# A change to a kernel

A Trainium2 kernel in raw Bass. Each change is traced through the code before it is run; then its result is given, and at the end why.

## The inputs

From the reference program:

~~~python
D_MODEL = 1024
BATCH = 1
SEQ = 512
DEPTH = 1
D_MIX = D_MODEL
RET_HEADS = 4
RET_WIDTH = D_MIX // 2
RET_HEAD_DIM = RET_WIDTH // RET_HEADS
RET_CHUNK = 128
ROPE_BASE = 10000.0
SGU_GROUPS = 4
SGU_WIDTH = D_MIX - RET_WIDTH
SGU_GROUP_DIM = SGU_WIDTH // SGU_GROUPS
SGU_CHUNK = 128
IN_COLS = 4 * RET_WIDTH + 2 * SGU_WIDTH
N_EXPERT_GROUPS = 4
EXPERTS_PER_GROUP = 8
TOP_K = 2
EXPERT_FF = D_MODEL // 4
ROUTER_BIAS_SCALE = 0.01
EPS = 1e-6
kernel_name = 'hybrid_retention_sgu_hmoe_block'
_drawn_inputs = setup_inputs
def setup_inputs(seed: int = 0) -> dict:
    key = jax.random.key(seed)
    ks = jax.random.split(key, 17)
    G, E, F = N_EXPERT_GROUPS, EXPERTS_PER_GROUP, EXPERT_FF
    nrm = jax.random.normal
    return {
        'x': nrm(ks[0], (BATCH, SEQ, D_MODEL), jnp.float32),
        'positions': jnp.broadcast_to(jnp.arange(SEQ, dtype=jnp.int32), (BATCH, SEQ)),
        'norm_mix_gain': 1.0 + 0.02 * nrm(ks[1], (DEPTH, D_MODEL), jnp.float32),
        'w_in': nrm(ks[2], (DEPTH, D_MODEL, IN_COLS), jnp.float32) * D_MODEL ** -0.5,
        'ret_gn_gain': 1.0 + 0.02 * nrm(ks[3], (DEPTH, RET_WIDTH), jnp.float32),
        'sgu_norm_gain': 1.0 + 0.02 * nrm(ks[4], (DEPTH, SGU_WIDTH), jnp.float32),
        'sgu_w': nrm(ks[5], (DEPTH, SGU_GROUPS, SGU_CHUNK, SGU_CHUNK), jnp.float32) * SGU_CHUNK ** -0.5,
        'sgu_b': 1.0 + 0.1 * nrm(ks[6], (DEPTH, SGU_GROUPS, SGU_CHUNK), jnp.float32),
        'w_out': nrm(ks[7], (DEPTH, D_MIX, D_MODEL), jnp.float32) * D_MIX ** -0.5,
        'norm_ffn_gain': 1.0 + 0.02 * nrm(ks[8], (DEPTH, D_MODEL), jnp.float32),
        'w_router_group': nrm(ks[9], (DEPTH, D_MODEL, G), jnp.float32) * D_MODEL ** -0.5,
        'b_router_group': ROUTER_BIAS_SCALE * nrm(ks[10], (DEPTH, G), jnp.float32),
        'w_router_expert': nrm(ks[11], (DEPTH, G, D_MODEL, E), jnp.float32) * D_MODEL ** -0.5,
        'b_router_expert': ROUTER_BIAS_SCALE * nrm(ks[12], (DEPTH, G, E), jnp.float32),
        'w_expert_gate_up': nrm(ks[13], (DEPTH, G, E, D_MODEL, F), jnp.float32) * D_MODEL ** -0.5,
        'w_expert_up': nrm(ks[14], (DEPTH, G, E, D_MODEL, F), jnp.float32) * D_MODEL ** -0.5,
        'w_expert_down': nrm(ks[15], (DEPTH, G, E, F, D_MODEL), jnp.float32) * F ** -0.5,
        'final_norm_gain': 1.0 + 0.02 * nrm(ks[16], (D_MODEL,), jnp.float32),
    }
def setup_inputs(seed=0):
    import zlib
    import numpy as np
    out = dict(_drawn_inputs(seed))
    spreads = {}
    factors = {'ret_gn_gain': 8.933,
     'sgu_norm_gain': 11.403,
     'b_router_group': 11.735,
     'b_router_expert': 18.801,
     'final_norm_gain': 8.176,
     'norm_ffn_gain': 2.748}
    for name, (base, spread) in spreads.items():
        noise = np.random.default_rng([zlib.crc32(name.encode()), seed]).standard_normal(out[name].shape)
        drawn = base * np.exp(spread * noise) if base else spread * noise
        out[name] = __import__('jax').numpy.asarray(drawn.astype(out[name].dtype))
    for name, factor in factors.items():
        out[name] = (out[name] * factor).astype(out[name].dtype)
    return out
~~~

## The kernel

This version passes the check below. Parts that the changes do not touch are left out, as marked.

~~~python
from contextlib import ExitStack
import numpy as np
import concourse.bass as bass
from concourse import mybir
P = 128
F32 = mybir.dt.float32
F32R = mybir.dt.float32r
F16 = mybir.dt.float16
I32 = mybir.dt.int32
U32 = mybir.dt.uint32
ALU = mybir.AluOpType
ACT = mybir.ActivationFunctionType
AX = mybir.AxisListType.X
D = 1024
S = 512
NT = S // P
ND = D // P
H = 4
DH = 128
HALF = DH // 2
R = H * DH
NB_IN = 6
NB = NB_IN + 2
G = 4
EPG = 8
NE = G * EPG
FF = 256
NF = FF // P
TOPK = 2
WIN = 64
RANKS = S
NWIN = RANKS // WIN
UNUSED = 2048
NPAIR = NE // 2
EPS = 1e-6
ROPE_BASE = 10000.0
NEG = -3.0e38
MAGIC = 1.5 * 2.0 ** 23
PI_BELOW = 3.1415925
TWO_PI = (6.28125, 4059 * 2.0 ** -21, 2 * np.pi - 6.28125 - 4059 * 2.0 ** -21)
RAW = 4
RING = 6
GP = RING // 2
NGROUP = NPAIR // GP
LAST = NPAIR - GP * (NGROUP - 1)
SMALL = 16 * 15
BLOCK_COL = [1, 0, 2, 5, 4, 3]
KB, QB, VB, VSB, UB, GB = range(6)
STEPS = [(b, k) for b in range(NB_IN) for k in range(ND)] + \
        [(NB_IN + c, k) for c in range(2) for k in (4, 5, 6, 7, 0, 1, 2, 3)]
NSTEP = len(STEPS)
C_ID, C_CAUSAL = 0, 128
C_QD, C_KD, C_CD, C_FREQ, C_I32, C_EPS = 256, 260, 264, 268, 332, 364
C_N = 368
H_BEFORE, H_ONES, H_PLACE, H_BASE, H_ROW = 0, 128, 256, 384, 416
H_N = H_ROW + TOPK * NT * 2
# ... lines 57 to 77 left out
class Banks:
    def __init__(self, banks, full, read):
        self.banks, self.full, self.read, self.order = banks, full, read, {}
    def add(self, item):
        self.order[item] = len(self.order)
    def turn(self, item):
        return self.order[item] % len(self.banks), self.order[item] // len(self.banks)
    def bank(self, item):
        return self.banks[self.turn(item)[0]]
    def filled(self, item):
        return self.full[self.turn(item)[0]]
    def done(self, item):
        return self.read[self.turn(item)[0]]
    def wait_free(self, eng, item):
        i, before = self.turn(item)
        if before:
            eng.wait_ge(self.read[i], before)
    def wait_full(self, eng, item):
        i, before = self.turn(item)
        eng.wait_ge(self.full[i], before + 1)
    def wait_read(self, eng, item):
        i, before = self.turn(item)
        eng.wait_ge(self.read[i], before + 1)
class Chain:
    def __init__(self, eng, sem):
        self.eng, self.sem, self.n = eng, sem, 0
    def __call__(self, ins):
        ins.then_inc(self.sem, 1)
        self.n += 1
    def settle(self):
        self.eng.wait_ge(self.sem, self.n)
INPUTS = ["x", "positions", "norm_mix_gain", "w_in", "ret_gn_gain", "sgu_norm_gain", "sgu_w", "sgu_b",
          "w_out", "norm_ffn_gain", "w_router_group", "b_router_group", "w_router_expert",
          "b_router_expert", "w_expert_gate_up", "w_expert_up", "w_expert_down", "final_norm_gain"]
def flat(ap):
    return ap.rearrange("p a b c -> p (a b c)")
def build(nc, A, out):
    ctx = ExitStack()
    with ctx:
        at = {"next": 0}
        base = (nc.sbuf_base + 63) // 64 * 64
        def place(name, shape, dt, offset):
            return nc.alloc_sbuf_tensor_at("sb_" + name, list(shape), dt, offset=base + offset)
        def sb(name, shape, dt=F32):
            size = int(np.prod(shape[1:])) * (2 if dt == F16 else 4)
            t = place(name, shape, dt, at["next"])
            at["next"] += (size + 31) // 32 * 32
            return t
        def psum(name):
            return ctx.enter_context(nc.psum_tensor("ps_" + name, [P, 512], F32))
        def sem(name):
            return ctx.enter_context(nc.semaphore(name))
        KiB = 1024
# ... lines 131 to 143 left out
        gnaggr = sb("gnaggr", [P, NT, H, 2])
        gnrs = sb("gnrs", [P, 2, NT, H])
        vss = sb("vss", [P, 3, NT, G])
        actT = sb("actT", [P, 2, NF, WIN])
        silu_g = sb("silu_g", [P, 2, NF, WIN])
        crowded = sb("crowded", [P, 1], I32)
        most = sb("most", [P, 1])
        gsub = sb("gsub", [P, NT, G])
# ... lines 152 to 167 left out
        pairs = sb("pairs", [P, NT, TOPK, NE], F16)
# ... lines 169 to 180 left out
        hx = place("hx", [P, NT, D], F32, arena + 4 * KiB)
        xsT = place("xsT", [P, ND, P], F32, arena + 4 * KiB)
        ysb = place("ysb", [P, D], F32, arena + 8 * KiB)
        at["next"] = arena + 24 * KiB
        ring = at["next"]
        slot_size = 24 * KiB
        wg = [place(f"wg{i}", [P, ND, FF], F32, ring + slot_size * i) for i in range(RING)]
        wu = [place(f"wu{i}", [P, ND, FF], F32, ring + slot_size * i + 8 * KiB) for i in range(RING)]
        wd = [place(f"wd{i}", [P, NF, D], F32, ring + slot_size * i + 16 * KiB) for i in range(RING)]
        rows = ring + slot_size
        krow = place("krow", [P, NT, H, DH], F32, rows)
        vrow = place("vrow", [P, NT, H, DH], F32, rows + 8 * KiB)
# ... lines 193 to 225 left out
        bk = [psum(f"bank{i}") for i in range(8)]
        hx_rows = nc.dram_tensor("hx_rows", [S, D], F32).ap()
        y_rows = nc.dram_tensor("y_rows", [TOPK * S, D], F32).ap()
# ... lines 229 to 270 left out
        s_xsT = sem("window_halves_ready")
        s_auxf = [sem(f"aux_bank_full{i}") for i in range(2)]
        s_auxr = [sem(f"aux_bank_read{i}") for i in range(2)]
        s_mainf = [sem(f"main_bank_full{i}") for i in range(6)]
        s_mainr = [sem(f"main_bank_read{i}") for i in range(6)]
        s_wgu = [sem(f"gate_up_weights_loaded{i}") for i in range(RING)]
        s_wd = [sem(f"down_weights_loaded{i}") for i in range(RING)]
        s_gu = sem("gate_up_done")
        s_silu = sem("silu_made")
        s_act = sem("activation_made")
        s_down = sem("down_done")
        s_yl = sem("expert_rows_left_half_made")
        s_yr = sem("expert_rows_right_half_made")
        s_yout = sem("expert_rows_stored")
        g_w = sem("general_weights_loaded")
# ... lines 286 to 291 left out
        g_xsT = sem("general_halves_ready")
        g_gu = sem("general_gate_up_done")
        g_silu = sem("general_silu_made")
        g_act = sem("general_activation_made")
        g_down = sem("general_down_done")
        g_yl = sem("general_rows_left_half_made")
        g_yr = sem("general_rows_right_half_made")
        g_yout = sem("general_rows_stored")
# ... lines 300 to 331 left out
        for _, item in beside:
            if item[0] not in ("logits", "ranks"):
                aux.add(item)
        def heads(bank):
            return bank[:, :].rearrange("p (h d) -> p h d", h=H)
        ident = const[:, C_ID:C_ID + P]
        causal = const[:, C_CAUSAL:C_CAUSAL + P]
        before = consth[:, H_BEFORE:H_BEFORE + P]
        ones = consth[:, H_ONES:H_ONES + P]
        def along(ap, n):
            return ap.unsqueeze(1).broadcast_to([P, n, ap.shape[1]])
        def spread(ap, n):
            return ap.unsqueeze(len(ap.shape)).broadcast_to([*ap.shape, n])
        w_gate = A["w_expert_gate_up"].rearrange("l g e (p k) f -> (l g e) p k f", p=P)
        w_up = A["w_expert_up"].rearrange("l g e (p k) f -> (l g e) p k f", p=P)
        w_down = A["w_expert_down"].rearrange("l g e (p j) n -> (l g e) p j n", p=P)
        def one(ap, e):
            return ap[bass.ds(e, 1)].squeeze(0) if not isinstance(e, int) else ap[e]
        block = ctx.enter_context(nc.Block())
        def at_least(eng, sem, i, mul, add):
            if isinstance(i, int):
                if mul * i + add > 0:
                    eng.wait_ge(sem, mul * i + add)
            else:
                eng.wait_ge(sem, i * mul + add)
        def group_loop(eng, group):
            group(0, GP)
            with eng.Fori(1, NGROUP - 1) as r:
                group(r, GP)
            group(NGROUP - 1, LAST)
        def comes(r, q):
            return not isinstance(r, int) or GP * r + q < NPAIR
        def if_crowded(eng):
            eng.wait_ge(s_crowd, 1)
            return eng.If(eng.value_load(crowded[0:1, 0:1], min_val=0, max_val=1) >= 1)
        def gate_up_bank(s):
            return bk[s % 2][:, 0:2 * NF * WIN].rearrange("p (c w) -> p c w", w=WIN)
        down_bank = [bk[2], bk[3]]
        ids_bank = bk[4]
        half_bank = [bk[6], bk[7]]
        def wait_step(eng, g):
            if g % ND == ND - 1:
                main.wait_full(eng, (STEPS[g][0], NT - 1))
            else:
                eng.wait_ge(s_step, g + 1 - g // ND)
        def tokens(t):
            return slice(t * P, (t + 1) * P)
        def half_rows(half):
            return slice(4 * half, 4 * half + 4)
        @block.sync
        def _(sp):
            for t in range(NT):
                sp.dma_start(x[:, t, :], A["x"][0, tokens(t), :]).then_inc(s_x[t], 16)
            def gate_up(slot, e, *sems):
                sp.dma_start(wg[slot][:], one(w_gate, e)).then_inc(sems[0], 16)
                sp.dma_start(wu[slot][:], one(w_up, e)).then_inc(sems[0], 16)
            def down(slot, e, sem):
                sp.dma_start(wd[slot][:], one(w_down, e)).then_inc(sem, 16)
            for g, (b, k) in enumerate(STEPS):
                if g >= RAW:
# ... lines 392 to 398 left out
                if g == 8:
                    gate_up(0, 0, s_wgu[0])
                    down(0, 0, s_wd[0])
                if g == 57:
                    aux.wait_read(sp, ("mT", NT - 2, 0))
                    aux.wait_read(sp, ("mT", NT - 1, 0))
                if g in (57, 60):
                    sp.dma_start(wg[1 + g // 60][:], one(w_gate, 1 + g // 60)
                                 ).then_inc(s_wgu[1 + g // 60], 16)
                if g in (58, 61):
                    sp.dma_start(wu[1 + g // 60][:], one(w_up, 1 + g // 60)
                                 ).then_inc(s_wgu[1 + g // 60], 16)
                if g == 59:
                    down(1, 1, s_wd[1])
            down(2, 2, s_wd[2])
            main.wait_full(sp, (NB - 1, NT - 1))
            gate_up(4, 4, s_wgu[4])
            for t in range(NT):
                sp.wait_ge(s_hx, t + 1)
                sp.dma_start(hx_rows[tokens(t), :], hx[:, t, :]).then_inc(s_hxout, 16)
            down(4, 4, s_wd[4])
            sp.wait_ge(s_xs, 16)
            main.wait_full(sp, ("logits",))
            for slot in (3, 5):
                gate_up(slot, slot, s_wgu[slot])
                down(slot, slot, s_wd[slot])
            def group(r, slots):
                for slot in range(slots):
                    e = r * RING + (slot + RING)
                    at_least(sp, s_gu, r, RING, slot + 1)
                    gate_up(slot, e, s_wgu[slot])
                    at_least(sp, s_down, r, RING, slot + 1)
                    down(slot, e, s_wd[slot])
            group(0, RING)
            with sp.Fori(1, NGROUP - 1) as r:
                group(r, RING)
            group(NGROUP - 1, 2 * LAST - RING)
            sp.wait_ge(s_down, NE)
            with if_crowded(sp):
                gate_up(0, 0, g_w)
                down(0, 0, g_w)
                with sp.Fori(1, NE) as e:
                    sp.wait_ge(g_down, e * NWIN)
                    gate_up(0, e, g_w)
                    down(0, e, g_w)
            sp.wait_ge(s_yout, 16 * NPAIR)
            with if_crowded(sp):
                sp.wait_ge(g_yout, 16 * NE * NWIN)
# ... lines 447 to 454 left out
        def _(act):
            small = [0]
            def load(dst, src, slow=False):
                act.dma_start(dst, src, allow_slow_non_contiguous=slow).then_inc(s_small, 16)
                small[0] += 16
# ... lines 460 to 476 left out
            def sum_squares(t, kind, scratch):
                if kind + t:
                    act.wait_ge(s_ss, NT * (kind // 2) + t)
                act.activation(scratch, x[:, t, :], ACT.Square,
                               accum_out=stat[:, 3 * kind, t:t + 1]).then_inc(s_ss, 1)
            def half_squares(t, half):
                if NT * half + t:
                    act.wait_ge(s_hss, NT * half + t)
                act.activation(wide[:], x[:, t, half * R:(half + 1) * R], ACT.Square,
                               accum_out=half_ss[:, half, t:t + 1]).then_inc(s_hss, 1)
            def deviation(kind, t, squares, bias):
                act.activation(stat[:, 3 * kind + 1, t], squares, ACT.Sqrt, scale=1.0 / D, bias=bias
                               ).then_inc(s_sd, 1)
            eps = const[:, C_EPS:C_EPS + 1]
            def w_high(g):
                b, k = STEPS[g]
                act.wait_ge(s_raw[g % RAW], 16 * (g // RAW + 1))
                if g >= RAW:
                    wait_step(act, g - RAW)
                    act.wait_ge(s_wlo, g - RAW + 1)
                act.activation(w_hi[:, g % RAW, :], w_raw[:, g % RAW, :], ACT.Copy,
                               scale=gmix[:, k:k + 1] if b < NB_IN else 1.0).then_inc(s_whi, 1)
            def read_aux(item, dst):
                aux.wait_full(act, item)
                act.activation(dst, heads(aux.bank(item)), ACT.Copy).then_inc(aux.done(item), 1)
            def transposed_high(name, dst, t, half):
                item = (name, t, half)
                aux.wait_full(act, item)
                act.activation(dst[:, half_rows(half), tokens(t)], heads(aux.bank(item)),
                               ACT.Copy).then_inc(s_thi, 1)
            def rows(b, dst, func):
                for t in range(NT):
                    main.wait_full(act, (b, t))
                    act.activation(dst[:, t, :], main.bank((b, t))[:, :], func
                                   ).then_inc(main.done((b, t)), 1)
# ... lines 512 to 576 left out
            act.activation(gexp[:], gsub[:], ACT.Exp).then_inc(s_exp, 1)
            act.wait_ge(s_arg, 2)
            act.activation(e2[:], esub[:], ACT.Exp).then_inc(s_exp, 1)
            def silu(r, s):
                at_least(act, s_gu, r, RING, s + 1)
                at_least(act, s_act, r, RING, s - 1)
                act.activation(silu_g[:, s % 2], gate_up_bank(s)[:, 0:NF, :], ACT.Silu
                               ).then_inc(s_silu, 1)
            def y_left(r, q):
                at_least(act, s_down, r, RING, 2 * q + 2)
                at_least(act, s_yout, r, 16 * GP, 16 * q)
                act.activation(ysb[:, 0:R], down_bank[0][:, :], ACT.Copy).then_inc(s_yl, 1)
            def group(r, pairs):
                for q in range(pairs):
                    silu(r, 2 * q + 1)
                    if comes(r, q + 1):
                        silu(r, 2 * q + 2)
                    y_left(r, q)
            silu(0, 0)
            group_loop(act, group)
            with if_crowded(act):
                act.wait_ge(s_yout, 16 * NPAIR)
                with act.Fori(0, NE * NWIN) as n:
                    act.wait_ge(g_gu, n + 1)
                    act.activation(silu_g[:, 0], gate_up_bank(0)[:, 0:NF, :], ACT.Silu
                                   ).then_inc(g_silu, 1)
                    act.wait_ge(g_down, n + 1)
                    act.activation(ysb[0:WIN, 0:R], down_bank[0][0:WIN, :], ACT.Copy
                                   ).then_inc(g_yl, 1)
                    act.wait_ge(g_yout, n * 16 + 16)
# ... lines 607 to 612 left out
        def _(pool):
# ... lines 614 to 637 left out
            def gather(dst, rows, sem):
                pool.indirect_dma_start(
                    out=dst, out_offset=None, in_=hx_rows[:, :],
                    in_offset=bass.IndirectOffsetOnAxis(ap=rows, axis=0),
                    bounds_check=S - 1, oob_is_err=False).then_inc(sem, 16)
            def scatter(src, rows, sem):
                pool.indirect_dma_start(
                    out=y_rows[:, :], out_offset=bass.IndirectOffsetOnAxis(ap=rows, axis=0),
                    in_=src, in_offset=None,
                    bounds_check=TOPK * S - 1, oob_is_err=False).then_inc(sem, 16)
            def gather_pair(r, q):
                at_least(pool, s_rowof, r, GP, q + 1)
                at_least(pool, s_tr, r, 2 * GP, 2 * q)
                pool.sem_inc(s_turn, 1)
                gather(xs[:], row_of[:, q % GP, 0:1], s_xs)
            def scatter_pair(r, q):
                at_least(pool, s_yl, r, GP, q + 1)
                at_least(pool, s_yr, r, GP, q + 1)
                pool.sem_inc(s_turn, 1)
                scatter(ysb[:], row_of[:, q % GP, 1:2], s_yout)
# ... lines 658 to 660 left out
            gather_pair(0, 1)
            def group(r, pairs):
                for q in range(pairs):
                    if comes(r, q + 2):
                        gather_pair(r, q + 2)
                    scatter_pair(r, q)
            group_loop(pool, group)
            with if_crowded(pool):
                pool.wait_ge(s_yout, 16 * NPAIR)
                with pool.Fori(0, NE * NWIN) as n:
                    pool.wait_ge(g_rowof, n + 1)
# ... lines 672 to 679 left out
        def _(dve):
            own = Chain(dve, c_dve)
            def rstd(kind, t, sds):
                dve.wait_ge(s_sd, sds)
                return dve.reciprocal(stat[:, 3 * kind + 2, t], stat[:, 3 * kind + 1, t])
            def rstd_of(kind, t):
                return stat[:, 3 * kind + 2, t:t + 1]
            def w_low(g):
                b, k = STEPS[g]
                dve.wait_ge(s_whi, g + 1)
                dst, raw, high = w_lo[:, g % RAW, :], w_raw[:, g % RAW, :], w_hi[:, g % RAW, :]
                if b < NB_IN:
                    ins = dve.scalar_tensor_tensor(dst, raw, gmix[:, k:k + 1], high.bitcast(F32),
                                                   ALU.mult, ALU.subtract)
                else:
                    ins = dve.tensor_tensor(dst, raw, high.bitcast(F32), ALU.subtract)
                ins.then_inc(s_wlo, 1)
            made = [0]
            def transposed_low(name, hi, lo, t, half):
                item = (name, t, half)
                made[0] += 1
                dve.wait_ge(s_thi, made[0])
                at = (slice(None), half_rows(half), tokens(t))
                dve.tensor_tensor(lo[at], heads(aux.bank(item)), hi[at].bitcast(F32), ALU.subtract
                                  ).then_inc(aux.done(item), 1)
            def normalise(t):
                dve.tensor_scalar(hrow[:, t % 2, :], x[:, t, :], rstd_of(0, t), None, ALU.mult
                                  ).then_inc(s_h, 1)
# ... lines 708 to 757 left out
            def mask(n):
                aux.wait_full(dve, ("scores", n))
                dve.tensor_tensor(scT[:, n % 2], heads(aux.bank(("scores", n))), along(causal, H),
                                  ALU.mult).then_inc(aux.done(("scores", n)), 1)
            def next_state(n):
                aux.wait_full(dve, ("kv", n))
                kv, decay = heads(aux.bank(("kv", n))), spread(const[:, C_CD:C_CD + H], DH)
                if n:
                    own(dve.tensor_tensor(kvt[:], kv, state[:, n % 2], ALU.add))
                    own.settle()
                    kv = kvt[:]
                dve.tensor_tensor(state[:, (n + 1) % 2], kv, decay, ALU.mult
                                  ).then_inc(aux.done(("kv", n)), 1)
            def variance(n):
                aux.wait_read(dve, ("o", n))
                for h in range(H):
                    own(dve.bn_stats(gnstat[:, n, h, :], orow[:, n, h, :]))
                own.settle()
                for h in range(H):
                    ins = dve.bn_aggr(gnaggr[:, n, h, :], gnstat[:, n, h, :])
                    if n == NT - 1 and h == H - 1:
                        ins.then_inc(s_gnv, 1)
            def gate_tokens(t):
                item = ("gating", t)
                aux.wait_full(dve, item)
                main.wait_read(dve, (UB, t))
                for g in range(G):
                    u = urow[:, t, g * P:(g + 1) * P]
                    ins = dve.scalar_tensor_tensor(u, aux.bank(item)[:, g * P:(g + 1) * P],
                                                   bsgu[:, g:g + 1], u, ALU.add, ALU.mult)
                ins.then_inc(aux.done(item), 1)
            def residual(c):
                for t in range(NT):
                    item = (NB_IN + c, t)
                    main.wait_full(dve, item)
                    part = x[:, t, c * R:(c + 1) * R]
                    dve.tensor_tensor(part, main.bank(item)[:, :], part, ALU.add
                                      ).then_inc(main.done(item), 1)
# ... lines 796 to 853 left out
            residual(1)
            rstd(1, slice(0, NT), 1 + NT).then_inc(s_rstd, 1)
            dve.wait_ge(s_rstd, 1)
            main.wait_full(dve, ("logits",))
# ... lines 858 to 903 left out
            def one_hots(width, src, sem):
                for t in range(NT):
                    for pick in range(TOPK):
                        ins = dve.tensor_scalar(onehot[:, pick, t, 0:width],
                                                consth[:, H_PLACE:H_PLACE + width],
                                                src[:, t, pick:pick + 1], None, ALU.is_equal)
                ins.then_inc(sem, 1)
            def hot(r, q):
                first = isinstance(r, int) and GP * r + q == 0
                at_least(dve, s_moved, r, GP, q)
                at_least(dve, s_ids, r, GP, q)
                src = place_of if first else place_on
                one_hots(P, src, s_hot)
                at_least(dve, s_hot, r, GP, q + 1)
                dve.tensor_scalar(place_on[:], src[:], -2.0 * RANKS, None, ALU.add
                                  ).then_inc(s_moved, 1)
            def row_numbers(r, q):
                at_least(dve, s_ids, r, GP, q + 1)
                at_least(dve, s_yout, r, 16 * GP, 16 * (q - GP + 1))
                dve.tensor_scalar(row_of[:, q % GP, :], ids_bank[:, 0:2], float(UNUSED), None, ALU.add
                                  ).then_inc(s_rowof, 1)
# ... lines 925 to 929 left out
            own.settle()
            dve.tensor_scalar(crowded[:], most[:], float(WIN), None, ALU.is_gt).then_inc(s_crowd, 1)
            dve.wait_ge(s_exp, 2)
            own(dve.tensor_reduce(gden[:], gexp[:], AX, ALU.add))
# ... lines 934 to 940 left out
            def gained(half, width, sem):
                ps = half_bank[half][:, 0:4 * P].rearrange("p (k w) -> p k w", k=4)[:, :, 0:width]
                dve.tensor_tensor(xsT[:, half_rows(half), 0:width], ps,
                                  spread(gffn_s[:, half_rows(half)], width), ALU.mult).then_inc(sem, 1)
            def gained_pair(r, q):
                at_least(dve, s_gu, r, RING, 2 * q)
                for half in range(2):
                    at_least(dve, s_tr, r, 2 * GP, 2 * q + half + 1)
                    gained(half, P, s_xsT)
            def multiply(r, s):
                at_least(dve, s_silu, r, RING, s + 1)
                at_least(dve, s_down, r, RING, s - 1)
                dve.tensor_tensor(actT[:, s % 2], silu_g[:, s % 2], gate_up_bank(s)[:, NF:2 * NF, :],
                                  ALU.mult).then_inc(s_act, 1)
            def y_right(r, q):
                at_least(dve, s_down, r, RING, 2 * q + 2)
                at_least(dve, s_yout, r, 16 * GP, 16 * q)
                dve.tensor_copy(ysb[:, R:D], down_bank[1][:, :]).then_inc(s_yr, 1)
            def group(r, pairs):
                for q in range(pairs):
                    multiply(r, 2 * q + 1)
                    if comes(r, q + 1):
                        gained_pair(r, q + 1)
                    if comes(r, q + 2):
                        hot(r, q + 2)
                        row_numbers(r, q + 2)
                    if comes(r, q + 1):
                        multiply(r, 2 * q + 2)
                    y_right(r, q)
            gained_pair(0, 0)
            multiply(0, 0)
            group_loop(dve, group)
            with if_crowded(dve):
                dve.wait_ge(s_yout, 16 * NPAIR)
                dve.tensor_copy(place_on[:], place_of[:]).then_inc(g_moved, 1)
                with dve.Fori(0, NE * NWIN) as n:
# ... lines 977 to 984 left out
                    for half in range(2):
                        dve.wait_ge(g_tr, n * 2 + (half + 1))
                        gained(half, WIN, g_xsT)
                    dve.wait_ge(g_silu, n + 1)
                    dve.tensor_tensor(actT[:, 0], silu_g[:, 0], gate_up_bank(0)[:, NF:2 * NF, :],
                                      ALU.mult).then_inc(g_act, 1)
                    dve.wait_ge(g_down, n + 1)
                    dve.tensor_copy(ysb[0:WIN, R:D], down_bank[1][0:WIN, :]).then_inc(g_yr, 1)
                    dve.wait_ge(g_yout, n * 16 + 16)
            dve.wait_ge(s_gain, 16)
            def finish(t):
                own(rstd(2, slice(t, t + 1), 2 + NT + t))
                own.settle()
                dve.scalar_tensor_tensor(outrow[:, t, :], x[:, t, :], rstd_of(2, t), gain_row[:],
                                         ALU.mult, ALU.mult).then_inc(s_out, 1)
# ... lines 1000 to 1010 left out
        def _(pe):
            def transposes(item, chunks, last=None):
                for i, chunk in enumerate(chunks):
                    ins = pe.transpose(aux.bank(item)[:, i * P:(i + 1) * P], chunk, ident)
                ins.then_inc(aux.filled(item), 1)
            def every_kth(row, half):
                cols = row[:].rearrange("p (q k) -> p k q", k=ND)
                return [cols[:, 4 * half + i, :] for i in range(4)]
            def head_products(item, left, right):
                for h in range(H):
                    ins = pe.matmul(aux.bank(item)[:, h * P:(h + 1) * P], left(h), right(h),
                                    start=True, stop=True)
                ins.then_inc(aux.filled(item), 1)
# ... lines 1024 to 1108 left out
            def step(g):
# ... lines 1110 to 1113 left out
                for t in range(NT):
                    if g == NB_IN * ND or g == NB_IN * ND + 4:
                        aux.wait_read(pe, ("mT", t, int(g == NB_IN * ND)))
                    if first:
                        main.wait_free(pe, (b, t))
# ... lines 1119 to 1138 left out
            def row_sums(width, sem):
                for pick in range(TOPK):
                    for t in range(NT):
                        c = H_ROW + 2 * (NT * pick + t)
                        ins = pe.matmul(ids_bank[0:width, 0:2], onehot[:, pick, t, 0:width],
                                        consth[:, c:c + 2], start=(pick + t == 0),
                                        stop=(pick == TOPK - 1 and t == NT - 1))
                ins.then_inc(sem, 1)
            def window_halves(sem):
                for half in range(2):
                    for i, cols in enumerate(every_kth(xs, half)):
                        ins = pe.transpose(half_bank[half][:, i * P:(i + 1) * P], cols, ident)
                    ins.then_inc(sem, 1)
            def gate_up(slot, first, bank):
                for w, c in ((wg[slot], 0), (wu[slot], NF)):
                    for f in range(NF):
                        for k in range(ND):
                            ins = pe.matmul(bank[:, c + f, :], w[:, k, f:FF:NF],
                                            xsT[:, k, first:first + WIN],
                                            start=(k == 0), stop=(k == ND - 1))
                return ins
            def down(slot, acts, first):
                for c in range(2):
                    for f in range(NF):
                        ins = pe.matmul(down_bank[c][first:first + WIN, :], acts[:, f, :],
                                        wd[slot][:, f, c * R:(c + 1) * R],
                                        start=(f == 0), stop=(f == NF - 1))
                return ins
            def pair_rows(r, q):
                at_least(pe, s_hot, r, GP, q + 1)
                at_least(pe, s_rowof, r, GP, q)
                row_sums(P, s_ids)
            def pair_halves(r, q):
                at_least(pe, s_xs, r, 16 * GP, 16 * (q + 1))
                at_least(pe, s_xsT, r, 2 * GP, 2 * q)
                window_halves(s_tr)
            def expert_gate_up(r, s):
                slot = s % RING
                if s % 2 == 0:
                    at_least(pe, s_xsT, r, 2 * GP, s + 2)
                at_least(pe, s_wgu[slot], r, 32, 32 * (s // RING + 1))
                at_least(pe, s_act, r, RING, s - 1)
                gate_up(slot, s % 2 * WIN, gate_up_bank(s)).then_inc(s_gu, 1)
            def expert_down(r, s):
                slot = s % RING
                at_least(pe, s_wd[slot], r, 16, 16 * (s // RING + 1))
                at_least(pe, s_act, r, RING, s + 1)
                if s % 2 == 0:
                    at_least(pe, s_yl, r, GP, s // 2)
                    at_least(pe, s_yr, r, GP, s // 2)
                down(slot, actT[:, s % 2], s % 2 * WIN).then_inc(s_down, 1)
            def group(r, pairs):
                for q in range(pairs):
                    expert_gate_up(r, 2 * q + 1)
                    if comes(r, q + 1):
                        pair_halves(r, q + 1)
                    expert_down(r, 2 * q)
                    if comes(r, q + 2):
                        pair_rows(r, q + 2)
                    if comes(r, q + 1):
                        expert_gate_up(r, 2 * q + 2)
                    expert_down(r, 2 * q + 1)
            pair_rows(0, 0)
            pair_rows(0, 1)
            pair_halves(0, 0)
            pe.wait_ge(s_crowd, 1)
            expert_gate_up(0, 0)
            group_loop(pe, group)
            with if_crowded(pe):
                pe.wait_ge(s_yl, NPAIR)
                pe.wait_ge(s_yr, NPAIR)
                with pe.Fori(0, NE) as e:
                    with pe.Fori(0, NWIN) as w:
# ... lines 1212 to 1215 left out
                        window_halves(g_tr)
                        pe.wait_ge(g_xsT, n * 2 + 2)
                        pe.wait_ge(g_w, e * 48 + 48)
                        gate_up(0, 0, gate_up_bank(0)).then_inc(g_gu, 1)
                        pe.wait_ge(g_act, n + 1)
                        down(0, actT[:, 0], 0).then_inc(g_down, 1)
                        pe.wait_ge(g_yl, n + 1)
                        pe.wait_ge(g_yr, n + 1)
def kernel(**inputs):
    from concourse import bacc
    from concourse.bass_utils import run_bass_kernel_spmd
    nc = bacc.Bacc("TRN2", target_bir_lowering=False, num_devices=1)
    wide, half = constants()
    arrays = {"in_" + n: np.ascontiguousarray(inputs[n]) for n in INPUTS}
    arrays["in_constants"], arrays["in_constants_half"] = wide, half
    A = {n[3:]: nc.dram_tensor(n, a.shape, mybir.dt.from_np(a.dtype), kind="ExternalInput").ap()
         for n, a in arrays.items()}
    out = nc.dram_tensor("out", (1, S, D), F32, kind="ExternalOutput").ap()
    build(nc, A, out)
    r = run_bass_kernel_spmd(nc, [arrays], core_ids=[0])
    return r.results[0]["out"]
~~~

## The check

Each version is built for the chip and then run in the instruction-level simulator with its race detector on. The run must end, and the outputs must be finite and agree with the reference within bounds. A version can fail by a data race, a semaphore race, a deadlock, NaN or inf, wrong values, a read of memory that it has not written, or a refusal by the build. The simulator fills memory that was never written with NaN and refuses most reads of bytes that still belong to an earlier tile.

## Change 1, to the kernel above

~~~diff
--- before.py
+++ after.py
@@ -144,8 +144,9 @@
         gnaggr = sb("gnaggr", [P, NT, H, 2])
         gnrs = sb("gnrs", [P, 2, NT, H])
         vss = sb("vss", [P, 3, NT, G])
-        actT = sb("actT", [P, 2, NF, WIN])
-        silu_g = sb("silu_g", [P, 2, NF, WIN])
+        actT = sb("actT", [P, NF, P])
+        silu_g = sb("silu_g", [P, FF])
+        acts = sb("acts", [P, FF])
         crowded = sb("crowded", [P, 1], I32)
         most = sb("most", [P, 1])
         gsub = sb("gsub", [P, NT, G])
@@ -184,8 +185,7 @@
         at["next"] = arena + 24 * KiB
         ring = at["next"]
         slot_size = 24 * KiB
-        wg = [place(f"wg{i}", [P, ND, FF], F32, ring + slot_size * i) for i in range(RING)]
-        wu = [place(f"wu{i}", [P, ND, FF], F32, ring + slot_size * i + 8 * KiB) for i in range(RING)]
+        wgu = [place(f"wgu{i}", [P, ND, 2, FF], F32, ring + slot_size * i) for i in range(RING)]
         wd = [place(f"wd{i}", [P, NF, D], F32, ring + slot_size * i + 16 * KiB) for i in range(RING)]
         rows = ring + slot_size
         krow = place("krow", [P, NT, H, DH], F32, rows)
@@ -273,11 +273,13 @@
         s_auxr = [sem(f"aux_bank_read{i}") for i in range(2)]
         s_mainf = [sem(f"main_bank_full{i}") for i in range(6)]
         s_mainr = [sem(f"main_bank_read{i}") for i in range(6)]
-        s_wgu = [sem(f"gate_up_weights_loaded{i}") for i in range(RING)]
-        s_wd = [sem(f"down_weights_loaded{i}") for i in range(RING)]
+        s_wgu = [sem(f"gate_up_weights_loaded{q}") for q in range(GP)]
+        s_wd = [sem(f"down_weights_loaded{q}") for q in range(GP)]
         s_gu = sem("gate_up_done")
         s_silu = sem("silu_made")
         s_act = sem("activation_made")
+        s_at = sem("activation_transposed")
+        s_actT = sem("transposed_activation_ready")
         s_down = sem("down_done")
         s_yl = sem("expert_rows_left_half_made")
         s_yr = sem("expert_rows_right_half_made")
@@ -293,6 +295,8 @@
         g_gu = sem("general_gate_up_done")
         g_silu = sem("general_silu_made")
         g_act = sem("general_activation_made")
+        g_at = sem("general_activation_transposed")
+        g_actT = sem("general_transposed_activation_ready")
         g_down = sem("general_down_done")
         g_yl = sem("general_rows_left_half_made")
         g_yr = sem("general_rows_right_half_made")
@@ -364,8 +368,7 @@
         def if_crowded(eng):
             eng.wait_ge(s_crowd, 1)
             return eng.If(eng.value_load(crowded[0:1, 0:1], min_val=0, max_val=1) >= 1)
-        def gate_up_bank(s):
-            return bk[s % 2][:, 0:2 * NF * WIN].rearrange("p (c w) -> p c w", w=WIN)
+        gate_up_bank, act_bank = bk[0], bk[1]
         down_bank = [bk[2], bk[3]]
         ids_bank = bk[4]
         half_bank = [bk[6], bk[7]]
@@ -382,9 +385,13 @@
         def _(sp):
             for t in range(NT):
                 sp.dma_start(x[:, t, :], A["x"][0, tokens(t), :]).then_inc(s_x[t], 16)
-            def gate_up(slot, e, *sems):
-                sp.dma_start(wg[slot][:], one(w_gate, e)).then_inc(sems[0], 16)
-                sp.dma_start(wu[slot][:], one(w_up, e)).then_inc(sems[0], 16)
+            def gate(slot, e, sem):
+                sp.dma_start(wgu[slot][:, :, 0, :], one(w_gate, e)).then_inc(sem, 16)
+            def up(slot, e, sem):
+                sp.dma_start(wgu[slot][:, :, 1, :], one(w_up, e)).then_inc(sem, 16)
+            def gate_up(slot, e, sem):
+                gate(slot, e, sem)
+                up(slot, e, sem)
             def down(slot, e, sem):
                 sp.dma_start(wd[slot][:], one(w_down, e)).then_inc(sem, 16)
             for g, (b, k) in enumerate(STEPS):
@@ -402,38 +409,41 @@
                 if g == 57:
                     aux.wait_read(sp, ("mT", NT - 2, 0))
                     aux.wait_read(sp, ("mT", NT - 1, 0))
-                if g in (57, 60):
-                    sp.dma_start(wg[1 + g // 60][:], one(w_gate, 1 + g // 60)
-                                 ).then_inc(s_wgu[1 + g // 60], 16)
-                if g in (58, 61):
-                    sp.dma_start(wu[1 + g // 60][:], one(w_up, 1 + g // 60)
-                                 ).then_inc(s_wgu[1 + g // 60], 16)
+                    gate(1, 1, s_wgu[0])
+                if g == 58:
+                    up(1, 1, s_wgu[0])
                 if g == 59:
-                    down(1, 1, s_wd[1])
-            down(2, 2, s_wd[2])
+                    down(1, 1, s_wd[0])
+                if g == 60:
+                    gate(2, 2, s_wgu[1])
+                if g == 61:
+                    up(2, 2, s_wgu[1])
+            down(2, 2, s_wd[1])
             main.wait_full(sp, (NB - 1, NT - 1))
-            gate_up(4, 4, s_wgu[4])
+            gate_up(4, 4, s_wgu[2])
             for t in range(NT):
                 sp.wait_ge(s_hx, t + 1)
                 sp.dma_start(hx_rows[tokens(t), :], hx[:, t, :]).then_inc(s_hxout, 16)
-            down(4, 4, s_wd[4])
+            down(4, 4, s_wd[2])
             sp.wait_ge(s_xs, 16)
             main.wait_full(sp, ("logits",))
             for slot in (3, 5):
-                gate_up(slot, slot, s_wgu[slot])
-                down(slot, slot, s_wd[slot])
-            def group(r, slots):
-                for slot in range(slots):
-                    e = r * RING + (slot + RING)
-                    at_least(sp, s_gu, r, RING, slot + 1)
-                    gate_up(slot, e, s_wgu[slot])
-                    at_least(sp, s_down, r, RING, slot + 1)
-                    down(slot, e, s_wd[slot])
-            group(0, RING)
+                gate_up(slot, slot, s_wgu[slot // 2])
+                down(slot, slot, s_wd[slot // 2])
+            def group(r, pairs):
+                for q in range(pairs):
+                    e = r * RING + (2 * q + RING)
+                    at_least(sp, s_gu, r, GP, q + 1)
+                    for i in range(2):
+                        gate_up(2 * q + i, e + i, s_wgu[q])
+                    at_least(sp, s_down, r, GP, q + 1)
+                    for i in range(2):
+                        down(2 * q + i, e + i, s_wd[q])
+            group(0, GP)
             with sp.Fori(1, NGROUP - 1) as r:
-                group(r, RING)
-            group(NGROUP - 1, 2 * LAST - RING)
-            sp.wait_ge(s_down, NE)
+                group(r, GP)
+            group(NGROUP - 1, LAST - GP)
+            sp.wait_ge(s_down, NPAIR)
             with if_crowded(sp):
                 gate_up(0, 0, g_w)
                 down(0, 0, g_w)
@@ -577,28 +587,23 @@
             act.activation(gexp[:], gsub[:], ACT.Exp).then_inc(s_exp, 1)
             act.wait_ge(s_arg, 2)
             act.activation(e2[:], esub[:], ACT.Exp).then_inc(s_exp, 1)
-            def silu(r, s):
-                at_least(act, s_gu, r, RING, s + 1)
-                at_least(act, s_act, r, RING, s - 1)
-                act.activation(silu_g[:, s % 2], gate_up_bank(s)[:, 0:NF, :], ACT.Silu
-                               ).then_inc(s_silu, 1)
+            def silu(r, q):
+                at_least(act, s_gu, r, GP, q + 1)
+                act.activation(silu_g[:], gate_up_bank[:, 0:FF], ACT.Silu).then_inc(s_silu, 1)
             def y_left(r, q):
-                at_least(act, s_down, r, RING, 2 * q + 2)
+                at_least(act, s_down, r, GP, q + 1)
                 at_least(act, s_yout, r, 16 * GP, 16 * q)
                 act.activation(ysb[:, 0:R], down_bank[0][:, :], ACT.Copy).then_inc(s_yl, 1)
             def group(r, pairs):
                 for q in range(pairs):
-                    silu(r, 2 * q + 1)
-                    if comes(r, q + 1):
-                        silu(r, 2 * q + 2)
+                    silu(r, q)
                     y_left(r, q)
-            silu(0, 0)
             group_loop(act, group)
             with if_crowded(act):
                 act.wait_ge(s_yout, 16 * NPAIR)
                 with act.Fori(0, NE * NWIN) as n:
                     act.wait_ge(g_gu, n + 1)
-                    act.activation(silu_g[:, 0], gate_up_bank(0)[:, 0:NF, :], ACT.Silu
+                    act.activation(silu_g[0:WIN, :], gate_up_bank[0:WIN, 0:FF], ACT.Silu
                                    ).then_inc(g_silu, 1)
                     act.wait_ge(g_down, n + 1)
                     act.activation(ysb[0:WIN, 0:R], down_bank[0][0:WIN, :], ACT.Copy
@@ -943,32 +948,33 @@
                 dve.tensor_tensor(xsT[:, half_rows(half), 0:width], ps,
                                   spread(gffn_s[:, half_rows(half)], width), ALU.mult).then_inc(sem, 1)
             def gained_pair(r, q):
-                at_least(dve, s_gu, r, RING, 2 * q)
+                at_least(dve, s_gu, r, GP, q)
                 for half in range(2):
                     at_least(dve, s_tr, r, 2 * GP, 2 * q + half + 1)
                     gained(half, P, s_xsT)
-            def multiply(r, s):
-                at_least(dve, s_silu, r, RING, s + 1)
-                at_least(dve, s_down, r, RING, s - 1)
-                dve.tensor_tensor(actT[:, s % 2], silu_g[:, s % 2], gate_up_bank(s)[:, NF:2 * NF, :],
-                                  ALU.mult).then_inc(s_act, 1)
+            def multiply(r, q):
+                at_least(dve, s_silu, r, GP, q + 1)
+                dve.tensor_tensor(acts[:], silu_g[:], gate_up_bank[:, FF:2 * FF], ALU.mult
+                                  ).then_inc(s_act, 1)
+            def transposed_acts(r, q):
+                at_least(dve, s_at, r, GP, q + 1)
+                dve.tensor_copy(actT[:], act_bank[:, 0:NF * P].rearrange("p (j w) -> p j w", j=NF)
+                                ).then_inc(s_actT, 1)
             def y_right(r, q):
-                at_least(dve, s_down, r, RING, 2 * q + 2)
+                at_least(dve, s_down, r, GP, q + 1)
                 at_least(dve, s_yout, r, 16 * GP, 16 * q)
                 dve.tensor_copy(ysb[:, R:D], down_bank[1][:, :]).then_inc(s_yr, 1)
             def group(r, pairs):
                 for q in range(pairs):
-                    multiply(r, 2 * q + 1)
+                    multiply(r, q)
+                    transposed_acts(r, q)
                     if comes(r, q + 1):
                         gained_pair(r, q + 1)
                     if comes(r, q + 2):
                         hot(r, q + 2)
                         row_numbers(r, q + 2)
-                    if comes(r, q + 1):
-                        multiply(r, 2 * q + 2)
                     y_right(r, q)
             gained_pair(0, 0)
-            multiply(0, 0)
             group_loop(dve, group)
             with if_crowded(dve):
                 dve.wait_ge(s_yout, 16 * NPAIR)
@@ -986,8 +992,11 @@
                         dve.wait_ge(g_tr, n * 2 + (half + 1))
                         gained(half, WIN, g_xsT)
                     dve.wait_ge(g_silu, n + 1)
-                    dve.tensor_tensor(actT[:, 0], silu_g[:, 0], gate_up_bank(0)[:, NF:2 * NF, :],
+                    dve.tensor_tensor(acts[0:WIN, :], silu_g[0:WIN, :], gate_up_bank[0:WIN, FF:2 * FF],
                                       ALU.mult).then_inc(g_act, 1)
+                    dve.wait_ge(g_at, n + 1)
+                    dve.tensor_copy(actT[:], act_bank[:, 0:NF * P].rearrange("p (j w) -> p j w", j=NF)
+                                    ).then_inc(g_actT, 1)
                     dve.wait_ge(g_down, n + 1)
                     dve.tensor_copy(ysb[0:WIN, R:D], down_bank[1][0:WIN, :]).then_inc(g_yr, 1)
                     dve.wait_ge(g_yout, n * 16 + 16)
@@ -1149,20 +1158,27 @@
                     for i, cols in enumerate(every_kth(xs, half)):
                         ins = pe.transpose(half_bank[half][:, i * P:(i + 1) * P], cols, ident)
                     ins.then_inc(sem, 1)
-            def gate_up(slot, first, bank):
-                for w, c in ((wg[slot], 0), (wu[slot], NF)):
-                    for f in range(NF):
-                        for k in range(ND):
-                            ins = pe.matmul(bank[:, c + f, :], w[:, k, f:FF:NF],
-                                            xsT[:, k, first:first + WIN],
-                                            start=(k == 0), stop=(k == ND - 1))
+            def gate_up(slots):
+                for k in range(ND):
+                    for i, slot in enumerate(slots):
+                        half = slice(i * WIN, (i + 1) * WIN)
+                        ins = pe.matmul(gate_up_bank[half, :], xsT[:, k, half],
+                                        wgu[slot][:, k].rearrange("p w f -> p (w f)"),
+                                        start=(k == 0), stop=(k == ND - 1))
                 return ins
-            def down(slot, acts, first):
+            def transposed_acts(sem):
+                cols = acts[:].rearrange("p (q j) -> p j q", j=NF)
+                for j in range(NF):
+                    ins = pe.transpose(act_bank[:, j * P:(j + 1) * P], cols[:, j, :], ident)
+                ins.then_inc(sem, 1)
+            def down(slots):
                 for c in range(2):
                     for f in range(NF):
-                        ins = pe.matmul(down_bank[c][first:first + WIN, :], acts[:, f, :],
-                                        wd[slot][:, f, c * R:(c + 1) * R],
-                                        start=(f == 0), stop=(f == NF - 1))
+                        for i, slot in enumerate(slots):
+                            half = slice(i * WIN, (i + 1) * WIN)
+                            ins = pe.matmul(down_bank[c][half, :], actT[:, f, half],
+                                            wd[slot][:, f, c * R:(c + 1) * R],
+                                            start=(f == 0), stop=(f == NF - 1))
                 return ins
             def pair_rows(r, q):
                 at_least(pe, s_hot, r, GP, q + 1)
@@ -1172,37 +1188,31 @@
                 at_least(pe, s_xs, r, 16 * GP, 16 * (q + 1))
                 at_least(pe, s_xsT, r, 2 * GP, 2 * q)
                 window_halves(s_tr)
-            def expert_gate_up(r, s):
-                slot = s % RING
-                if s % 2 == 0:
-                    at_least(pe, s_xsT, r, 2 * GP, s + 2)
-                at_least(pe, s_wgu[slot], r, 32, 32 * (s // RING + 1))
-                at_least(pe, s_act, r, RING, s - 1)
-                gate_up(slot, s % 2 * WIN, gate_up_bank(s)).then_inc(s_gu, 1)
-            def expert_down(r, s):
-                slot = s % RING
-                at_least(pe, s_wd[slot], r, 16, 16 * (s // RING + 1))
-                at_least(pe, s_act, r, RING, s + 1)
-                if s % 2 == 0:
-                    at_least(pe, s_yl, r, GP, s // 2)
-                    at_least(pe, s_yr, r, GP, s // 2)
-                down(slot, actT[:, s % 2], s % 2 * WIN).then_inc(s_down, 1)
+            def pair_gate_up(r, q):
+                at_least(pe, s_xsT, r, 2 * GP, 2 * q + 2)
+                at_least(pe, s_act, r, GP, q)
+                at_least(pe, s_wgu[q % GP], r, 64, 64 * (q // GP + 1))
+                gate_up((2 * q % RING, 2 * q % RING + 1)).then_inc(s_gu, 1)
+            def pair_down(r, q):
+                at_least(pe, s_act, r, GP, q + 1)
+                transposed_acts(s_at)
+                at_least(pe, s_wd[q % GP], r, 32, 32 * (q // GP + 1))
+                at_least(pe, s_actT, r, GP, q + 1)
+                at_least(pe, s_yl, r, GP, q)
+                at_least(pe, s_yr, r, GP, q)
+                down((2 * q % RING, 2 * q % RING + 1)).then_inc(s_down, 1)
             def group(r, pairs):
                 for q in range(pairs):
-                    expert_gate_up(r, 2 * q + 1)
+                    pair_gate_up(r, q)
                     if comes(r, q + 1):
                         pair_halves(r, q + 1)
-                    expert_down(r, 2 * q)
                     if comes(r, q + 2):
                         pair_rows(r, q + 2)
-                    if comes(r, q + 1):
-                        expert_gate_up(r, 2 * q + 2)
-                    expert_down(r, 2 * q + 1)
+                    pair_down(r, q)
             pair_rows(0, 0)
             pair_rows(0, 1)
             pair_halves(0, 0)
             pe.wait_ge(s_crowd, 1)
-            expert_gate_up(0, 0)
             group_loop(pe, group)
             with if_crowded(pe):
                 pe.wait_ge(s_yl, NPAIR)
@@ -1216,9 +1226,11 @@
                         window_halves(g_tr)
                         pe.wait_ge(g_xsT, n * 2 + 2)
                         pe.wait_ge(g_w, e * 48 + 48)
-                        gate_up(0, 0, gate_up_bank(0)).then_inc(g_gu, 1)
+                        gate_up((0,)).then_inc(g_gu, 1)
                         pe.wait_ge(g_act, n + 1)
-                        down(0, actT[:, 0], 0).then_inc(g_down, 1)
+                        transposed_acts(g_at)
+                        pe.wait_ge(g_actT, n + 1)
+                        down((0,)).then_inc(g_down, 1)
                         pe.wait_ge(g_yl, n + 1)
                         pe.wait_ge(g_yr, n + 1)
 def kernel(**inputs):
~~~

### Trace

1. The diff in order.
 - SBUF: `actT` becomes [P, NF, P], `silu_g` [P, FF], and `acts` [P, FF] is new.
 - Ring: `wg`/`wu` merge into `wgu` [P, ND, 2, FF] at the same slot base.
 - Semaphores: `s_wgu` and `s_wd` shrink from 6 to 3; `s_at`, `s_actT`, `g_at` and `g_actT` are new.
 - PSUM: `gate_up_bank` = bk[0], `act_bank` = bk[1].
 - SP: gate/up loads are split, prefetch steps 57 to 61 rewritten, the refill loop goes per pair.
 - ACT: one `silu` per pair.
 - DVE: `multiply` per pair, new `transposed_acts`, `multiply(0, 0)` removed.
 - PE: `gate_up`, `transposed_acts`, `down`, `pair_gate_up`, `pair_down`, new group order, `expert_gate_up(0, 0)` removed.
 - Crowded branch: follows the same stages on WIN rows.

2. Space and ring bytes. `actT` was 2·2·64·4 = 1024 bytes and is 2·128·4 = 1024; `silu_g` stays 1024; `acts` adds 1024. The total cannot be formed, since allocations are left out. `wgu` is 8·2·256·4 = 16 KiB per slot, ending where `wd` begins.

3. Does the earlier touch of slot 1's second 8 KiB hit live data? `gate(1, 1, ...)` at g = 57 writes strided through both `krow` and `vrow`, where the old gate load touched only the first. It follows `aux.wait_read(sp, ("mT", NT - 2, 0))` and the NT - 1 wait. The retention half of mT is made after the products over K and V, so both rows are dead by then, as far as the printed lines reach. Slot 2's earlier tenants are in left-out lines.

4. Do the shared load counts stay unambiguous? For `s_wgu[0]`, slots 0 and 1 give four DMAs, hence 64; the wait for pair 0 is 64·(0 // 3 + 1) = 64, for r = 1 it is 128, and for the last group's q = 3 (r = 4) it is 256 + 128 = 384. A refill is issued only after `at_least(sp, s_gu, r, GP, q + 1)`, when PE has already consumed the full 64, so increments of two rounds never mix. The Trainium skill's DMA page says only the full count means landed; each wait asks for a full count. SP refills: r = 0 gives experts 6 to 11, r = 3 gives 24 to 29, and the last call with LAST - GP = 1 gives 30 and 31. This balances.

5. Layout. Gate/up output is [64 rows, 512] per half, one 2 KiB bank, K = 128, moving 512 columns: legal. The two experts alternate over k with their own `start`, on partitions 0-63 and 64-127. The Trainium skill's PSUM page makes the cleared region bank × written quadrants, so neither start clears the other's bits. `acts` column 2q + j goes through `cols[:, j, :]` to `act_bank[q, j*P + w]`, which matches `w_down`'s "(p j) n". The values agree.

6. Buffer reuse.
 - bk[0]: PE rewrites it after `s_act` ≥ q, and `multiply` followed `silu`, so both readers are finished.
 - `silu_g`: `silu(q+1)` waits `s_gu` ≥ q + 2, behind PE's wait for `s_act` ≥ q + 1.
 - `acts`: DVE rewrites it after its own wait on `s_at`.
 - `act_bank`: PE waited `s_actT` in the preceding `pair_down`.
 - `actT`: `y_right(q)` waits `s_down` ≥ q + 1 before the next copy.
 - `down_bank`: the `s_yl`/`s_yr` ≥ q waits remain.
 No race shows here.

7. Crowded branch. `transposed_acts(g_at)` reads all 128 partitions of `acts` while the branch writes only 64; the rest would hold the last pair's finite values, and `down((0,))` uses only columns 0-63 of `actT`. No stale value is used.

8. Can the queues advance under the new order? DVE's first trip, q = 0, is `multiply(0, 0)`, `transposed_acts(0, 0)`, `gained_pair(0, 1)`, `hot(0, 2)`, `row_numbers(0, 2)`, `y_right(0, 0)`. PE's first trip is `pair_gate_up(0, 0)`, `pair_halves(0, 1)`, `pair_rows(0, 2)`, `pair_down(0, 0)`.
 PE: `pair_gate_up(0, 0)` needs `s_xsT` ≥ 2, `s_wgu[0]` ≥ 64, and raises `s_gu` to 1. `pair_halves(0, 1)` needs `s_xs` ≥ 32 from the gather issued before Pool's loop, and `s_xsT` ≥ 2; it passes. `pair_rows(0, 2)` then runs `at_least(pe, s_hot, r, GP, q + 1)`, that is `s_hot` ≥ 3.
 DVE: `multiply(0, 0)` passes after `silu(0, 0)`, `s_act` = 1. `transposed_acts(0, 0)` runs `at_least(dve, s_at, r, GP, q + 1)`, that is `s_at` ≥ 1.

9. Who raises those two? `s_at` is raised only by `transposed_acts(s_at)` inside `pair_down(0, 0)`, behind `pair_rows(0, 2)` in PE's stream. The third `s_hot` increment comes from `one_hots(P, src, s_hot)` in `hot(0, 2)`, behind `transposed_acts(0, 0)` in DVE's stream. Each engine has its own in-order instruction stream and blocks at its wait. PE waits for DVE's `hot(0, 2)`; DVE waits for PE's `pair_down(0, 0)`.

10. Could left-out DVE lines have already supplied the third `s_hot`? PE's prologue takes `pair_rows(0, 0)` and `(0, 1)`, and Pool likewise gathers pair 1 before its loop, so the prologue matches two hots. The printed group starts at `hot(r, q + 2)`, whose wait `s_moved` ≥ 2 and advance of `place_on` put it third; an extra one would shift every later pair. Even then q = 1 would repeat the cycle, with PE at `s_hot` ≥ 4 and DVE at `s_at` ≥ 2 before `hot(0, 3)`.

11. Why the earlier order had no such cycle: DVE reached `hot` after `multiply(1)` and `gained_pair(1)`, whose waits were met by `expert_gate_up(0, 1)` and `pair_halves(0, 1)`, both ahead of `pair_rows(0, 2)` on PE. The new transposition wait on DVE is the one PE work item issued behind `pair_rows`.

12. Weighing. Layout, counts and buffer reuse close; the unseen slot 2 tenants and total space leave small doubt. The cycle in steps 8 and 9 is independent of timing and arises at the first expert pair. The forecast is a deadlock: PE at `s_hot` ≥ 3, DVE at `s_at` ≥ 1, with ACT, Pool and SP then stuck behind `s_down`, `s_yl` and `s_rowof`.

Verdict before the run: it deadlocks (chance of passing: 3 in 100).

### Result

The version deadlocked.

~~~text
DeadlockException: Deadlock detected!
simulate(): machine quiescent with 8 timeline(s) still parked — deadlock:
  Core 0: DVE waits for PE, PE waits for DVE.
  The program has branches, so an instruction said to be still to come may never run.
  Core 0: DVE is stuck at I-1817 (TensorCopy, kernel.py:961): activation_transposed (Sem174) is 0 and must be >= 1. PE I-3493 (Matmult, kernel.py:1172) would add 1, but comes 10 instructions after I-3482, where PE is stuck; 9 more instructions would add to it.
  Core 0: PE is stuck at I-3482 (EventSemaphore, just before kernel.py:1152): place_one_hots_made (Sem142) is 2 and must be >= 3. DVE I-1832 (TensorScalarPtr, kernel.py:912) would add 1, but comes 12 instructions after I-1817, where DVE is stuck; 7 more instructions would add to it.
  Core 0: PL is stuck at I-1175 (EventSemaphore, just before kernel.py:644): row_numbers_made (Sem145) is 2 and must be >= 3. DVE I-1836 (TensorScalarPtr, kernel.py:928) would add 1, but comes 14 instructions after I-1817, where DVE is stuck; 7 more instructions would add to it.
  Core 0: SP is stuck at I-373 (DMACopy, kernel.py:396): down_done (Sem176) is 0 and must be >= 1. PE I-3503 (Matmult, kernel.py:1179) would add 1, but comes 19 instructions after I-3482, where PE is stuck; 9 more instructions would add to it.
  Core 0: ACT is stuck at I-978 (Activation, kernel.py:596): down_done (Sem176) is 0 and must be >= 1. PE I-3503 (Matmult, kernel.py:1179) would add 1, but comes 19 instru
~~~

## Trying a fix

Steps 8 and 9 found it: DVE stands at `activation_transposed` 0, needing 1, and PE at `place_one_hots_made` 2, needing 3. DVE must issue `hot(r, q + 2)` before waiting for the transposes; moving the DVE copy supplies that and keeps PE's order. The ACT message is cut.

~~~diff
--- before.py
+++ after.py
@@ -968,5 +968,4 @@
                 for q in range(pairs):
                     multiply(r, q)
-                    transposed_acts(r, q)
                     if comes(r, q + 1):
                         gained_pair(r, q + 1)
@@ -974,4 +973,5 @@
                         hot(r, q + 2)
                         row_numbers(r, q + 2)
+                    transposed_acts(r, q)
                     y_right(r, q)
             gained_pair(0, 0)
~~~

DVE now serves `gained_pair`, `hot` and `row_numbers` in the order in which PE issues `pair_halves` and `pair_rows`, then takes the transposes of `pair_down`. `actT` stays protected by the preceding `y_right`, and `acts` by the `s_at` wait before the next `multiply`. All counts and allocations are unchanged. The risk is a second fault in code that the deadlock kept from running, such as the interleaved accumulation in `down` or the ring refills; both balance in the printed lines. Chance of passing: 90 in 100.

The patched version passed the check.

The run confirms that the order change ends the deadlock and that no second fault hid behind it in the check; the patched version was not run on a chip. The patch cures the fault. It gives up the earlier place of the `actT` copy, now behind `gained_pair` too, a move not run alone. "DVE must issue" is too strong: PE could instead issue `transposed_acts(s_at)` before `pair_rows(r, q + 2)`; this was not tried.

## Why change 1 failed

Of two in-order streams that wait on each other, one has to issue what the other needs before its own wait. This follows from the code's waits and the message, with the Trainium skill's architecture page giving each engine its own instruction stream. Before the change, DVE's waits ahead of `hot` were met by PE work ahead of `pair_rows`. The cycle lies in the program orders of the two engines, and no timing can lift it, so a chip would hang too.

The trace in hindsight. The forecast was right. Steps 8 and 9 decided it; the message prints the same two counts.

Step 10 is false in "Even then q = 1 would repeat the cycle": with one extra hot beforehand, `hot(0, 2)` at q = 0 would bring `s_hot` to 4, meeting `pair_rows(0, 3)`. The result settles its doubt: the count was 2.

Step 11's "the one PE work item issued behind `pair_rows`" is false: `y_right` also waits on `s_down`, raised behind it, but DVE reaches that after `hot`.

Step 12's "`s_yl`" is false: Pool is stuck at row numbers, SP and ACT at `s_down`.

Step 3 and the space doubt in step 2 rested on left-out lines; the patched version, which keeps those loads and allocations, passed the check.

To carry over. When a change adds a wait on another engine's result, list the waits that the other engine must pass before producing it. Check that each of those that the waiting engine must meet, itself or through a third engine, is met before the new wait.
